# A change to a kernel

A Trainium2 kernel in Tile. Each change is traced through the code before it is run; then its result is given, and at the end why.

## The inputs

From the reference program:

~~~python
D_MODEL = 1024
BATCH = 1
SEQ = 256
DEPTH = 2
N_MIXERS = 2
N_CONV_LAYERS = (DEPTH + 1) // 2
N_MLA_LAYERS = DEPTH // 2
N_DENSE_LAYERS = (DEPTH + 1) // 2
N_MOE_LAYERS = DEPTH // 2
CONV_WIDTH = 3
N_HEADS = 8
QK_NOPE_DIM = 128
QK_ROPE_DIM = 64
QK_HEAD_DIM = QK_NOPE_DIM + QK_ROPE_DIM
V_HEAD_DIM = 128
Q_LORA_RANK = 384
KV_LORA_RANK = 256
ROPE_THETA = 10000.0
Q_BLOCK = 128
D_FF_DENSE = 2816
N_EXPERTS = 8
TOP_K = 2
D_FF_EXPERT = 2048
EPS = 1e-6
DEPTH_2 = 1
CHUNK = 64
MEM_LEN = 256
FOX_HEADS = 8
FOX_HEAD_DIM = 64
FOX_WIDTH = FOX_HEADS * FOX_HEAD_DIM
POOL_WIDTH = D_MODEL - FOX_WIDTH
POOL_WINDOWS = (2, 4, 8, 16)
POOL_GROUPS = len(POOL_WINDOWS)
POOL_GROUP_DIM = POOL_WIDTH // POOL_GROUPS
IN_COLS = 3 * FOX_WIDTH + POOL_WIDTH + FOX_HEADS
MEM_HEADS = 4
MEM_HEAD_DIM = 128
MEM_WIDTH = MEM_HEADS * MEM_HEAD_DIM
D_FF = ((-(-8 * D_MODEL // 3) + 255) // 256) * 256
_drawn_inputs = setup_inputs
def setup_inputs(seed=0):
    out = dict(first_inputs(seed))
    for name, value in second_inputs(seed + 1).items():
        if name != "x":
            out[name + "_2"] = value
    return out
def setup_inputs(seed=0):
    import zlib
    import numpy as np
    out = dict(_drawn_inputs(seed))
    spreads = {}
    factors = {'mla_q_a_norm': 8.0,
     'mla_kv_a_norm': 6.504,
     'mla_q_norm': 8.0,
     'mla_k_norm': 7.701,
     'g_q_fox_2': 6.218,
     'g_k_fox_2': 8.0,
     'g_mem_q_2': 8.0,
     'g_mem_kv_2': 8.0,
     'g_q_mem_2': 8.0,
     'g_k_mem_2': 8.0,
     'g_ffn_2': 8.0}
    for name, (base, spread) in spreads.items():
        noise = np.random.default_rng([zlib.crc32(name.encode()), seed]).standard_normal(out[name].shape)
        drawn = base * np.exp(spread * noise) if base else spread * noise
        out[name] = __import__('jax').numpy.asarray(drawn.astype(out[name].dtype))
    for name, factor in factors.items():
        out[name] = (out[name] * factor).astype(out[name].dtype)
    return out
~~~

## The kernel

This version passes the check below. Parts that the changes do not touch are left out, as marked.

~~~python
import math
from contextlib import ExitStack
import numpy as np
import concourse.bass as bass
import concourse.tile as tile
from concourse import mybir
from concourse.masks import make_identity
from concourse._compat import with_exitstack
F32 = mybir.dt.float32
F32R = mybir.dt.float32r
BF16 = mybir.dt.bfloat16
I32 = mybir.dt.int32
# ... lines 13 to 16 left out
PSUM = bass.MemoryType.PSUM
P = 128
D = 1024
S = 256
NT = S // P
KD = D // P
EPS = 1e-6
FF = 2816
NF = FF // P
NEG = -1e30
NH = 8
NOPE = 128
ROPE = 64
QK = NOPE + ROPE
QL = 384
KVL = 256
NE = 8
FE = 2048
CAP = 128
FH = 8
FD = 64
FW = 512
MH = 4
MD = 128
INV_FREQ = (10000.0 ** (-np.arange(0, ROPE, 2) / ROPE)).astype(np.float32)
TWO_PI = 2 * math.pi
C1 = 6.28125
C2 = float(np.float32(TWO_PI - C1))
C3 = float(np.float32(TWO_PI - C1 - C2))
# ... lines 46 to 52 stand in the diff
CONV_ORDER = ("x00 x01 f1 f2 T x02 f2 x03 f2 f2 f2 C x04 f2 x05 g0 x06 g1 f2 f1 g2 x07 f1 f2 f1 f1 x08 o0 g3 f1 f2 "
    "f1 f1 g4 f2 x09 g5 x10 x11 f2 f1 o1 g6 g7 f2 zp000 f2 zp010 zp100 zp110 f2 zp001 zp011 f1 zr00 zp101 "
    "zr01 zp111 zs00 zs01 zn0 f1 f1 f2 zt zr10 f1 f2 f2 zs10 f1 zr11 f1 f1 zs11 zn1 f1")
FFN_HEAD = ("f1 f2 a00 f2 f1 a10 f2 f1 w a20 f1 f2 a21 a01 a30 f2 a31 f2 a11 f1 f2 f2 f2 f1 f1 f2 A u04 f2 f2 f2 "
    "f1 T f2 u05 f1 f1 f1 o0 o1 f2 f2 f2 f2 o2 f1 f2 f2 u06 f1 f2 u07 f1 f2 f1 f2 f1")
FFN_TAIL = ("f1 zp000 f2 zp010 zp001 zp011 zr00 zs00 f2 zp100 zr01 zs01 zp101 f2 zn0 zr10 f2 zp110 f1 zs10 zp111 "
    "zr11 zt zs11 zn1")
MLA_ORDER = ("b00 B a00 f2 w f2 p a10 a01 b01 c0 f2 f1 a11 f2 b10 c1 L0 b11 h0 L1 f2 h1 k00 l0 k01 f2 k10 l1 f2 "
    "k11 q00 f2 q01 n0 f1 r0 q10 q11 u0 f2 k20 R0 K0 Q0 r1 f1 k21 f1 f2 s00 s01 n1 m0 e0 u1 Q1 d00 q20 "
    "d01 K1 R1 q21 n2 r2 f2 s10 y01 f1 s11 f2 y00 m1 e1 u2 Q2 k30 q30 R2 d10 K2 d11 q31 f2 k31 y11 v0 n3 "
    "s21 y10 r3 s20 m2 f2 e2 u3 f1 Q3 d20 v1 d21 o0 f1 N0 K3 R3 s30 s31 f1 y20 f1 m3 e3 f2 o1 d30 d31 f2 "
    "f1 f1 f1 N1 N2 y30 y21 f2 y31 f1 v3 f1 f2 f2 v2 N3 f1 zp010 N4 f1 zp000 zp011 f1 zp001 zr00 zp110 "
    "zp100 zp101 zr01 zp111 zs00 zs01 zn0 zr10 f1 zs10 zr11 zt zs11 zn1")
ROUTE_ORDER = ("k00 f1 n0 w P0 k01 r0 n1 k10 r1 P1 R k11 K O S f2 f1 G0 f1 G1 f1 B f2")
TAIL_ORDER = ("v00 d00 d01 d10 d20 d11 h0 d21 f2 c00 h1 c10 v01 c11 zs10 f1 f2 f2 f2 zs00 zs11 c01 zs01 zn0 f1 zn1 "
    "v10 f2 zt f2 f2 f2 f1 v11 V f2")
FOX_ORDER = ("w b a000 a010 S00 a001 a100 F0 f1 f2 U00 a011 S01 F1 a101 f2 U01 D a111 S11 a110 a201 a200 S10 a210 "
    "f2 U11 U10 f2 C f2 Q0 V0 a211 f2 K0 f1 Q1 s00 f2 f2 f2 s01 m0 V1 f1 f1 e0 d00 g0 g1 K2 x0 y00 d01 f1 "
    "K1 f2 y01 x1 s11 s10 m1 v0 e1 Q2 d10 d11 f2 f1 f1 g3 f1 y10 g2 y11 s20 s21 v1 K3 f1 m2 f2 Q3 e2 d20 "
    "f2 d21 x3 x2 s30 y20 s31 m3 f2 e3 f1 d30 y21 d31 o0 y31 v2 y30 o1 zp010 f1 f2 v3 zp000 f1 zp001 f1 "
    "zr00 zp011 zp100 zr01 zs00 zs01 f2 zp101 f1 f1 f2 zn0 zr10 zp110 zt zp111 zr11 f2 zs10 zs11 zn1 f1")
MEM_ORDER = ("a00 a10 q0 Q0 w a01 f2 f1 a11 q1 s00 m00 s01 m01 e00 Q1 d00 s10 e01 m10 y00 s11 d01 y01 m11 e10 d10 "
    "v0 e11 y10 zp010 zp000 zp001 d11 f2 zr00 y11 f1 v1 zp011 zp100 zp110 zp101 zr01 zs00 zs01 zn0 f2 zt "
    "zr10 zp111 f1 zr11 zs10 f1 zs11 zn1 f2")
FFN2_HEAD = ("f2 f2 a00 a10 f2 f1 f2 w a20 f2 f1 a01 a21 a11 a30 a31 f1 f1 A f2 u04 f1 f2 f1 T f2 f2 u05 f2 f2 f1 "
    "f2 u06 o0 f2 f2 u07 o1 o2")
FFN2_TAIL = ("zp110 f1 f2 zp010 zp000 zp100 zp111 zp101 zp011 zp001 zr01 zr11 zr10 zr00 f1")
class Chunk:
    def __init__(self, src, cols):
        self.src, self.cols = src, cols
        self.raw = self.hi = self.lo = None
        self.first = self.last = None
# ... lines 85 to 92 stand in the diff
                return h[:, k - k0, s], l[:, k - k0, s]
class Body:
    def __init__(self, ctx, tc, t, out):
        self.ctx, self.tc, self.nc, self.t, self.out = ctx, tc, tc.nc, t, out
        ent = ctx.enter_context
        self.const = ent(tc.tile_pool(name="const", bufs=1))
        self.raw = ent(tc.tile_pool(name="raw", bufs=RAW))
        self.wsp = ent(tc.tile_pool(name="wsp", bufs=WSP))
        self.act = ent(tc.tile_pool(name="act", bufs=1))
        self.ps = ent(tc.tile_pool(name="ps", bufs=1, space=PSUM))
        self.n = 0
        self.steps = []
    def chunk(self, src, cols=2048):
        return Chunk(src, cols)
    def add(self, fn, *chunks, rate=None):
        for c in chunks:
            if c.first is None:
# ... lines 110 to 112 left out
    def run(self):
        order = list(dict.fromkeys(c for _, chunks, _ in self.steps for c in chunks))
        at = {c: i for i, c in enumerate(order)}
        self.loaded = done = need = 0
        def piece():
# ... lines 118 to 122 left out
                c.hi = self.wsp.tile([P, c.cols], F32R, tag="wh", name=f"wh{i}")
                c.lo = self.wsp.tile([P, c.cols], F32R, tag="wl", name=f"wl{i}")
            w = c.cols // PIECES
            w = slice(j * w, (j + 1) * w)
            self.split_to(c.hi[:, w], c.lo[:, w], c.raw[:, w])
            return done + 1
        def fill(n):
            nonlocal done
            for _ in range(n):
# ... lines 132 to 153 left out
        c.raw = self.raw.tile([P, c.cols], F32, tag="raw", name=f"raw{self.loaded}")
# ... lines 155 to 158 left out
    def bank(self, tag="b", dt=F32):
        self.n += 1
        return self.ps.tile([P, 512 if dt == F32 else 1024], dt, tag=tag, name=f"ps{self.n}", bufs=BANKS[tag])
    def buf(self, tag, shape, dt=F32):
        self.n += 1
        return self.act.tile(shape, dt, tag=tag, name=f"{tag}_{self.n}", bufs=TAGS.get(tag, 1 if tag.startswith("row") else 2))
    def split(self, src):
        n = src.shape[-1]
        if n == S:
            both = self.buf("w2", [P, 2, S], F32R)
            hi, lo = both[:, 0], both[:, 1]
        else:
            hi, lo = self.buf("w2", [P, n], F32R), self.buf("w2", [P, n], F32R)
        self.split_to(hi, lo, src)
        return hi, lo
    def split_to(self, hi, lo, src):
        self.nc.scalar.copy(hi, src)
        self.nc.vector.tensor_tensor(lo, src, hi.bitcast(F32), ALU.subtract)
    def mm3(self, ps, a, b, start, stop):
        mm = self.nc.tensor.matmul
# ... lines 179 to 184 stand in the diff
        self.nc.sync.dma_start(r, bass.AP(tensor=v.tensor, offset=v.offset + self.t["off"][name], ap=[[0, P], [1, n]]))
        return r
    def rstd(self, tag, ss, n, width):
        nc = self.nc
        v, r = self.buf(tag + "v", [P, n]), self.buf(tag + "r", [P, n])
        nc.vector.tensor_scalar(v, ss, 1.0 / width, EPS, op0=ALU.mult, op1=ALU.add)
        nc.gpsimd.tensor_tensor(r, v, self.mhalf[:, :n], ALU.pow)
        return r
    def setup(self, gain):
        nc, c = self.nc, self.const
        self.x = c.tile([P, NT, D], F32, name="x")
        for t in range(NT):
            nc.sync.dma_start(self.x[:, t], self.t["x"][t * P:(t + 1) * P])
            if t == 0:
                gain()
        self.ident = c.tile([P, P], F32, name="ident")
        make_identity(nc, self.ident)
        self.mhalf = c.tile([P, 16], F32, name="mhalf")
        nc.gpsimd.memset(self.mhalf, -0.5)
        b = self.bank("t")
        for i in range(WARM):
            nc.tensor.transpose(b[:, i % 4 * P:(i % 4 + 1) * P], self.ident, self.ident)
    def constants(self):
# ... lines 208 to 231 left out
        raw = self.buf("w2", [P, 2, KD, 8])
        nc.scalar.dma_start(raw, self.t["narrow"])
        both = c.tile([P, 2, KD, 16], F32R, name="nboth")
        nc.scalar.copy(both[:, :, :, :8], raw)
        nc.vector.tensor_tensor(both[:, :, :, 8:], raw, both[:, :, :, :8].bitcast(F32), ALU.subtract)
        self.router, self.wf = both[:, 0], both[:, 1]
    def rope_tables(self):
# ... lines 239 to 247 left out
        ang = self.buf("w2", [P, NT, R])
        for t in range(NT):
            nc.vector.tensor_scalar(ang[:, t], fr, posf[:, t:t + 1], None, op0=ALU.mult)
        n = self.buf("w2", [P, NT, R])
        ni = self.buf("w2", [P, NT, R], I32)
# ... lines 253 to 258 left out
        w = self.buf("w2", [P, NT, R])
        a2 = self.buf("w2", [P, NT, R])
# ... lines 261 to 273 left out
    def norm(self, gain, tag="n4"):
        return Norm(self, gain, None, None, tag)
    def closing(self, acc, work, nxt, first):
        chunks = list(dict.fromkeys(c for c, _, _ in work))
        def tile_(t, n, half):
            ts = slice(t * P, (t + 1) * P)
            if (t, n) not in acc:
                acc[t, n] = self.bank()
            for i, (c, r, get) in enumerate(work):
                if c is chunks[half]:
                    w = slice(r * D + n * 512, r * D + (n + 1) * 512)
                    h, l = get()
                    self.mm3(acc[t, n], (h[:, ts], l[:, ts]), c[w], first and i == 0, i == len(work) - 1)
# ... lines 287 to 291 left out
        return {"zp": lambda t, n, half: (lambda: tile_(t, n, half), chunks[half]), "zr": lambda t, n: (lambda: add(t, n),),
                **self.entering(nxt)}
    def entering(self, norm):
        return norm and {"zs": lambda t, n: (lambda: norm.stats(t, n),), "zn": lambda t: (lambda: norm.scale(t),),
                         "zt": lambda: (lambda: norm.turn(0),), "w": lambda: (lambda: norm.turn(1),)} or {}
    def project(self, acc, c, r, part, start):
        for t in range(NT):
            ts = slice(t * P, (t + 1) * P)
            for n in range(2):
                if start:
                    acc[t, n] = self.bank()
                w = slice(r * D + n * 512, r * D + (n + 1) * 512)
                self.mm3(acc[t, n], (part[0][:, ts], part[1][:, ts]), c[w], start, False)
    def conv(self, norm, nxt):
        nc, t_ = self.nc, self.t
        cin = [self.chunk(t_["conv_in"][i]) for i in range(12)]
        cout = [self.chunk(t_["conv_out"][i]) for i in range(4)]
# ... lines 309 to 331 stand in the diff
                self.project(acc, cout[d], r, got.pop(2 * d + r), d == 0 and r == 0)
        closing = self.closing(acc, [(cout[j // 2], j % 2, lambda j=j: got[j]) for j in range(4, 8)], nxt, False)
        self.play(CONV_HEAD, self.entering(norm))
        self.play(CONV_ORDER, {
            "x": lambda i, j: (lambda: features(10 * i + j), cin[10 * i + j]), "g": lambda j: (lambda: gated(j),),
            "o": lambda d: (lambda: out(d), cout[d]), "C": lambda: (self.constants,), "T": lambda: (self.rope_tables,), **closing})
    def ffn(self, norm, gu0, gu, down, nxt, orders):
        nc = self.nc
        c0 = [self.chunk(gu0[i]) for i in range(4)]
        cu = [self.chunk(gu[i]) for i in range(NF - 4)]
        cd = [self.chunk(down[i]) for i in range(NF // 2)]
        acc, got, rows = {}, {}, {}
        def row_part(i, t):
            if i % 2 == 0:
                rows[i // 2, t] = self.bank()
            for kk in range(4):
                k = 4 * (i % 2) + kk
                self.mm3(rows[i // 2, t], norm.xT(k, slice(t * P, (t + 1) * P)), c0[i][kk * 512:(kk + 1) * 512],
                         k == 0, k == KD - 1)
        def rows_act():
            hs = []
            for t in range(NT):
                sg, h = self.buf("w2", [P, 512]), self.buf("w2", [P, 512])
                nc.scalar.activation(sg, rows[0, t], AF.Silu)
                nc.vector.tensor_mul(h, sg, rows[1, t])
                hs.append(h)
            rows["h"] = hs
        def rows_turn():
            th, tl = self.buf("n4", [P, 4, S], F32R), self.buf("n4", [P, 4, S], F32R)
            for t in range(NT):
                b = self.bank("t")
                for k in range(4):
                    nc.tensor.transpose(b[:, k * P:(k + 1) * P], rows["h"][t][:, k * P:(k + 1) * P], self.ident)
                ts = slice(t * P, (t + 1) * P)
                self.split_to(th[:, :, ts], tl[:, :, ts], b.rearrange("p (k m) -> p k m", m=P))
# ... lines 367 to 380 stand in the diff
                self.project(acc, cd[d], r, got.pop(2 * d + r), d == 0 and r == 0)
        d = NF // 2 - 2
        step = self.closing(acc, [(cd[j // 2], j % 2, lambda j=j: got[j]) for j in range(2 * d, NF)], nxt, False)
        step.update({
            "a": lambda i, t: (lambda: row_part(i, t), c0[i]), "w": lambda: (lambda: norm.turn(1),),
            "A": lambda: (rows_act,), "T": lambda: (rows_turn,),
            "u": lambda i, j: (lambda: up(10 * i + j), cu[10 * i + j - 4]), "o": lambda d: (lambda: out(d), cd[d])})
        self.play(orders[0], step)
        for j in range(8, NF):
            self.add(lambda j=j: up(j), cu[j - 4])
            if j % 2 == 1 and j < NF - 1:
                d = (j - 3) // 2
                self.add(lambda d=d: out(d), cd[d])
        self.play(orders[1], step)
    def rows(self, acc, xT, c, k0, kn, cols, t, start, stop):
        if start:
            acc[t] = self.bank()
        for kk in range(kn):
            k = k0 + kk
            self.mm3(acc[t][:, :cols], xT(k, slice(t * P, (t + 1) * P)), c[kk * cols:(kk + 1) * cols],
                     start and kk == 0, stop and kk == kn - 1)
    def causal_scores(self, pairs):
        mm = self.nc.tensor.matmul
        b = self.bank()
        for t, o, d in ((0, b[:, :P], b[:, :P]), (1, b[:, P:384], b[:, 256:384])):
            ts = slice(t * P, (t + 1) * P)
            for i, (q, k) in enumerate(pairs):
                mm(o, lhsT=q[:, ts], rhs=k[:, :(t + 1) * P], start=i == 0, stop=False)
            mm(d, lhsT=self.identb, rhs=self.mask, start=False, stop=True)
        return b
    CUT = (0, slice(0, P)), (1, slice(P, 384))
# ... lines 412 to 417 left out
    def causal_exp(self, d, scale):
# ... lines 419 to 424 left out
        d["p"] = [self.buf("w2", [P, 384]) for _ in range(2)]
# ... lines 426 to 437 left out
    def causal_turn(self, d, h):
        nc = self.nc
        p = d["p"][h]
        b = self.bank("t")
        for c in range(3):
            nc.tensor.transpose(b[:, c * P:(c + 1) * P], p[:, c * P:(c + 1) * P], self.ident)
        pT = d["pT", h] = self.buf("w2", [P, 384])
        nc.scalar.copy(pT, b[:, :384])
    def causal_values(self, o, v, pT):
        mm = self.nc.tensor.matmul
        mm(o, lhsT=v[:, 0], rhs=pT[:, :S], start=True, stop=False)
        mm(o[:, P:], lhsT=v[:, 1], rhs=pT[:, S:], start=False, stop=True)
    def mla(self, norm, nxt, other):
# ... lines 451 to 461 left out
        def prepare():
            g["ch"], g["cl"] = self.buf("c6", [P, 5, S], F32R), self.buf("c6", [P, 5, S], F32R)
            g["kr"], g["ssr"] = self.buf("kr", [P, NT, ROPE]), self.buf("ssr", [P, NT])
        def latent(t, b, n, k0, gain):
            ss, dn, hn = self.buf("lss", [P, 1]), self.buf("q", [P, QL]), self.buf("q", [P, QL])
            nc.scalar.activation(self.buf("w2", [P, QL])[:, :n], b[:, :n], AF.Square, accum_out=ss)
# ... lines 468 to 471 left out
        def kv_latent(t):
            b = acckv[t]
            g["tkv", t] = latent(t, b, KVL, 3, g["kva"])
            nc.scalar.activation(self.buf("w2", [P, QL])[:, :ROPE], b[:, KVL:320], AF.Square,
                                 accum_out=g["ssr"][:, t:t + 1])
            kg = self.buf("kg", [P, 1, ROPE])
            nc.vector.tensor_mul(kg[:, 0], b[:, KVL:320], g["k"][:, NOPE:])
            self.rope(g["kr"][:, t:t + 1, None, :], kg[:, :, None, :], slice(t, t + 1), 1)
        def q_latent(t):
            g["tq", t] = latent(t, accq[t], QL, 0, g["qa"])
        def keys(c, t):
            ch, cl = g["ch"], g["cl"]
            if t == 0:
                st[c] = dict(k=self.buf("q", [P, NT, 2, QK]), v=self.buf("w2", [P, NT, 2, MD]),
                             ss=self.buf("pss", [P, 2, NT, 2]))
            k, v, ss = (st[c][n] for n in ("k", "v", "ss"))
            ts = slice(t * P, (t + 1) * P)
            b = self.bank()
            for i in range(2):
                self.mm3(b, (ch[:, 3 + i, ts], cl[:, 3 + i, ts]), ck[c][i * 512:(i + 1) * 512], i == 0, i == 1)
            bv = b.rearrange("p (h c d) -> p h c d", h=2, c=2)
            for h in range(2):
                nc.scalar.activation(self.buf("e1", [P, NOPE]), bv[:, h, 0], AF.Square, accum_out=ss[:, 1, t, h:h + 1])
            nc.scalar.copy(v[:, t], bv[:, :, 1])
            nc.vector.tensor_mul(k[:, t, :, :NOPE], bv[:, :, 0], g["k"][:, None, :NOPE].to_broadcast([P, 2, NOPE]))
        def queries(c, t):
# ... lines 498 to 501 left out
            ts = slice(t * P, (t + 1) * P)
            b = self.bank()
            for i in range(3):
                self.mm3(b[:, :384], (ch[:, i, ts], cl[:, i, ts]), cq[c][i * 384:(i + 1) * 384], i == 0, i == 2)
            bv = b[:, :384].rearrange("p (h d) -> p h d", d=QK)
            for h in range(2):
                nc.scalar.activation(self.buf("e1", [P, QK]), bv[:, h], AF.Square, accum_out=ss[:, 0, t, h:h + 1])
            nc.vector.tensor_mul(q[:, t], bv, g["q"][:, None, :].to_broadcast([P, 2, QK]))
        def norms(c):
            ss = st[c]["ss"]
            nc.vector.tensor_add(ss[:, 1], ss[:, 1], g["ssr"][:, :, None].to_broadcast([P, NT, 2]))
            st[c]["r"] = self.rstd("p", ss.rearrange("p a t h -> p (a t h)"), 8, QK)
        def rotate(c):
            d = st[c]
            qr, kr2 = self.buf("e1", [P, NT, 2, ROPE]), self.buf("e1", [P, NT, 2, ROPE])
            self.rope(qr, d["q"][:, :, :, NOPE:], slice(0, NT), 2)
            d["rope"] = qr, kr2
        def unit(c):
# ... lines 520 to 522 left out
            nc.vector.tensor_mul(d["rope"][1], g["kr"][:, :, None, :].to_broadcast([P, NT, 2, ROPE]),
                                 rk[:, :, :, None].to_broadcast([P, NT, 2, ROPE]))
            nc.vector.tensor_mul(k[:, :, :, :NOPE], k[:, :, :, :NOPE],
                                 rk[:, :, :, None].to_broadcast([P, NT, 2, NOPE]))
            rq = self.buf("prq", [P, 4])
            nc.vector.tensor_scalar(rq, r[:, :4], QK ** -0.5, None, op0=ALU.mult)
            d["rq"] = rq.rearrange("p (t h) -> p t h", h=2)
        def turn(c, w):
            d = st[c]
            b = self.bank("t")
            for i in range(2):
                for t in range(NT):
                    src = d["rope"][i][:, t].rearrange("p h d -> p (h d)") if w == "r" else d[w][:, t, i, :NOPE]
                    nc.tensor.transpose(b[:, i * S + t * P:i * S + (t + 1) * P], src, self.ident)
            o = d[w + "T"] = self.buf("w2", [P, 2, S])
            (nc.vector.tensor_copy if w == "q" else nc.scalar.copy)(o.rearrange("p h s -> p (h s)"), b)
        def scores(c, h):
            d = st[c]
            rs = slice(h * ROPE, (h + 1) * ROPE)
            d["b", h] = self.causal_scores([(d["qT"][:, h], d["kT"][:, h]), (d["rT"][rs, 0], d["rT"][rs, 1])])
# ... lines 543 to 549 stand in the diff
            hs = slice(2 * c, 2 * c + 2)
            self.split_to(g["oh"][:, hs], g["ol"][:, hs], o.rearrange("p (h s) -> p h s", s=S))
        def out(c):
            for r in range(2):
                self.project(acc, co[c], r, (g["oh"][:, 2 * c + r], g["ol"][:, 2 * c + r]), c == 0 and r == 0)
        step = self.closing(acc, [(co[j // 2], j % 2, lambda j=j: (g["oh"][:, j], g["ol"][:, j])) for j in range(4, 8)], nxt,
                            False)
        step.update({
            "a": lambda i, t: (lambda: self.rows(acckv, norm.xT, ca[i], 4 * i, 4, 320, t, i == 0, i == 1), ca[i]),
            "b": lambda i, t: (lambda: self.rows(accq, norm.xT, cb[i], 4 * i, 4, 384, t, i == 0, i == 1), cb[i]),
            "B": lambda: (begin,), "w": lambda: (lambda: norm.turn(1),), "p": lambda: (prepare,),
            "c": lambda t: (lambda: kv_latent(t),), "L": lambda t: (lambda: g["tkv", t](),),
            "h": lambda t: (lambda: q_latent(t),), "l": lambda t: (lambda: g["tq", t](),),
            "k": lambda c, t: (lambda: keys(c, t), ck[c]), "q": lambda c, t: (lambda: queries(c, t), cq[c]),
            "n": lambda c: (lambda: norms(c),), "r": lambda c: (lambda: rotate(c),), "u": lambda c: (lambda: unit(c),),
            "R": lambda c: (lambda: turn(c, "r"),), "Q": lambda c: (lambda: turn(c, "q"),),
            "K": lambda c: (lambda: turn(c, "k"),), "s": lambda c, h: (lambda: scores(c, h),),
# ... lines 567 to 572 left out
    def transposed(self, src, nk, xh, xl, t):
        b = self.bank("t")
        for k in range(nk):
            self.nc.tensor.transpose(b[:, k * P:(k + 1) * P], src[:, k * P:(k + 1) * P], self.ident)
        ts = slice(t * P, (t + 1) * P)
        self.split_to(xh[:, :nk, ts], xl[:, :nk, ts], b[:, :nk * P].rearrange("p (k m) -> p k m", m=P))
    def rope(self, dst, src, ts, nh):
# ... lines 580 to 583 left out
        tmp = self.buf("e1", [P, nt, nh, ROPE])
# ... lines 585 to 588 left out
    def moe(self, norm, nxt, other):
        nc, t_ = self.nc, self.t
        g = {}
        def parts(t):
            if t == 0:
                g["rh"], g["rl"] = self.buf("c6", [P, NT, D], F32R), self.buf("c6", [P, NT, D], F32R)
            self.split_to(g["rh"][:, t], g["rl"][:, t], norm.h[t])
        def narrow(t):
            ts = slice(t * P, (t + 1) * P)
            b = self.bank()
            for k in range(KD):
                xh, xl = norm.xT(k, ts)
                nc.tensor.matmul(b[:, :16], lhsT=xh, rhs=self.router[:, k], start=k == 0, stop=False)
                nc.tensor.matmul(b[:, :8], lhsT=xl, rhs=self.router[:, k, :8], start=False, stop=k == KD - 1)
            return b
        def route(t):
# ... lines 605 to 608 left out
            l2, l, p, m, s = (self.buf("r" + n, [P, NE]) for n in ("l2", "l", "p", "mx", "s"))
            nc.scalar.copy(l2, b[:, 8:16])
# ... lines 611 to 624 left out
        def rank():
            mask = g["mask"]
            b = self.bank()
            mm = nc.tensor.matmul
            mm(b[:, 0:8], lhsT=self.striu, rhs=mask[:, 0], start=True, stop=True)
            mm(b[:, 8:16], lhsT=self.onesb, rhs=mask[:, 0], start=True, stop=False)
            mm(b[:, 8:16], lhsT=self.striu, rhs=mask[:, 1], start=False, stop=True)
            mm(b[:, 16:24], lhsT=self.onesb, rhs=mask[:, 0], start=True, stop=False)
            mm(b[:, 16:24], lhsT=self.onesb, rhs=mask[:, 1], start=False, stop=True)
# ... lines 634 to 641 left out
        def overflow():
            most = nc.values_load(g["cnt"][0:1, 0:1], min_val=0, max_val=S)
            with self.tc.If(most > CAP):
                pos2 = self.buf("rpos2", [P, NT, NE])
                nc.vector.tensor_scalar(pos2, g["pos"], -float(CAP), None, op0=ALU.add)
# ... lines 647 to 649 left out
        step = {
            "n": lambda t: (lambda: g.update({("l", t): narrow(t)}),), "w": lambda: (lambda: norm.turn(1),),
# ... lines 652 to 658 left out
    def fox(self, norm, nxt):
# ... lines 660 to 672 left out
        def forget(t):
            ts = slice(t * P, (t + 1) * P)
            b = self.bank("t")
            for k in range(KD):
                xh, xl = norm.xT(k, ts)
                nc.tensor.matmul(b[:, :16], lhsT=xh, rhs=self.wf[:, k], start=k == 0, stop=False)
                nc.tensor.matmul(b[:, :8], lhsT=xl, rhs=self.wf[:, k, :8], start=False, stop=k == KD - 1)
            f2 = self.buf("f2", [P, FH])
            nc.vector.tensor_add(f2, g["bf"], b[:, 8:16])
            nc.vector.tensor_add(g["f"][:, t], f2, b[:, :8])
# ... lines 683 to 690 left out
        def sums():
            lf = g["lf"]
            b = self.bank("t")
# ... lines 694 to 703 left out
        def proj(i, ci, t):
            self.rows(acs[i], norm.xT, cin[2 * i + ci], 4 * ci, 4, FW, t, ci == 0, ci == 1)
        def square(i, t):
            av = acs[i][t].rearrange("p (h d) -> p h d", d=FD)
            sq, ss = self.buf("w2", [P, FH, FD]), self.buf("fss", [P, FH])
            qg = g["qg", i, t] = self.buf("w2", [P, FH, FD])
# ... lines 710 to 716 left out
        def vals(t):
            if t == 0:
                g["v"] = self.buf("n4", [P, NT, FW])
            nc.scalar.copy(g["v"][:, t], acs[2][t])
        def pooled(q):
            c = cpin[q // 2]
            if q == 0:
                g["zh"], g["zl"] = self.buf("n4", [P, 4, S], F32R), self.buf("n4", [P, 4, S], F32R)
            pb = self.bank("t")[:, :S]
            for i in range(KD):
                w = slice((q % 2 * KD + i) * P, (q % 2 * KD + i + 1) * P)
                self.mm3(pb, c[w], norm.xT(i), i == 0, i == KD - 1)
            win = 2 << q
            a = self.buf("e1", [P, 16 + S])
            nc.gpsimd.memset(a[:, :16], 0.0)
            nc.scalar.copy(a[:, 16:], pb)
            s, step = a, 1
            while step < win:
                n = self.buf("e1", [P, 16 + S])
# ... lines 736 to 739 left out
            m, e = self.buf("e1", [P, S]), self.buf("pe", [P, 16])
# ... lines 741 to 744 left out
        def mapped(q):
            ob = self.bank("t")[:, :S]
            self.mm3(ob, cpool[q * P:(q + 1) * P], g.pop(("m", q)), True, True)
            o = self.buf("e1", [P, S])
            nc.scalar.activation(o, ob, AF.Copy, scale=self.cols[:, 24 + q:25 + q])
            self.split_to(g["zh"][:, q], g["zl"][:, q], o)
        def turn(hp, i):
            b = self.bank("t")
# ... lines 753 to 755 left out
            d = g["T", hp, i] = self.buf("w2", [P, 2, S])
            (nc.scalar.copy if i else nc.vector.tensor_copy)(d[:W].rearrange("p h s -> p (h s)"), b[:W])
        def scores(hp, h):
            st.setdefault(hp, {})["b", h] = self.causal_scores([tuple(g["T", hp, i][:W, h] for i in range(2))])
        def values(hp):
            if hp == 0:
                g["fh"], g["fl"] = self.buf("c6", [P, 4, S], F32R), self.buf("c6", [P, 4, S], F32R)
            o = self.bank("t")
            d = st.pop(hp)
            for h in range(2):
                oo = o[:, h * S:(h + 1) * S]
                self.causal_values(oo, g["v"][:, :, hp * P:(hp + 1) * P], d["pT", h])
                ps = slice(h * FD, (h + 1) * FD)
                self.split_to(g["fh"][ps, hp], g["fl"][ps, hp], oo[ps])
# ... lines 770 to 775 left out
        step.update({
            "b": lambda: (begin,),
            "a": lambda i, ci, t: (lambda: proj(i, ci, t), cin[2 * i + ci]), "w": lambda: (lambda: norm.turn(1),),
            "S": lambda i, t: (lambda: square(i, t),), "U": lambda i, t: (lambda: unit(i, t),),
            "F": lambda t: (lambda: forget(t),), "D": lambda: (decay,), "C": lambda: (sums,), "V": lambda t: (lambda: vals(t),),
# ... lines 781 to 788 left out
    def mem_norm(self):
        nc = self.nc
        rows = [None] * NT
        def load(t):
            rows[t] = self.buf("n4", [P, D])
            nc.sync.dma_start(rows[t], self.t["mem"][t * P:(t + 1) * P])
        pieces = [(0, 3, "q"), (3, 3, "q"), (6, 2, "mx")]
        return Norm(self, "g_mem_kv", rows, pieces, "n4"), load
    def mem_rows(self, acc, out, gain, t):
        nc = self.nc
        if gain is None:
            nc.scalar.copy(out[:, t].rearrange("p h d -> p (h d)"), acc[t])
            return
        av = acc[t].rearrange("p (h d) -> p h d", d=MD)
        sq, ss, qg = self.buf("w2", [P, MH, MD]), self.buf("mss", [P, MH]), self.buf("w2", [P, MH, MD])
# ... lines 804 to 808 left out
    def mem_turn(self, src, tag):
        nc = self.nc
        d = self.buf(tag, [P, MH, S])
        for hp in range(2):
            b = self.bank("t")
# ... lines 814 to 816 left out
            (nc.vector.tensor_copy if hp else nc.scalar.copy)(d[:, 2 * hp:2 * hp + 2].rearrange("p h s -> p (h s)"), b)
        return d
    def mem(self, norm, nxt):
# ... lines 820 to 831 left out
        def query(t):
            av = aq[t].rearrange("p (h d) -> p h d", d=MD)
            ss, q = self.buf("mss", [P, MH]), self.buf("w2", [P, MH, MD])
            nc.vector.tensor_mul(q, av, g["q"][:, None, :].to_broadcast([P, MH, MD]))
            for h in range(MH):
                nc.scalar.activation(self.buf("e1", [P, MD]), av[:, h], AF.Square, accum_out=ss[:, h:h + 1])
            g["qr", t], g["r", t] = q, self.rstd("m", ss, MH, MD)
        def qturn(t):
            if t == 0:
                g["qT"] = self.buf("n4", [P, MH, S])
            b = self.bank("t")
# ... lines 843 to 845 left out
        def scores(t, c):
            b = g["b", t, c] = self.bank()
# ... lines 848 to 855 left out
        def exp(t, c):
# ... lines 857 to 861 left out
            p, b = self.buf("w2", [P, 2, S]), g.pop(("b", t, c))
            for i in range(2):
                h = slice(2 * c + i, 2 * c + i + 1)
# ... lines 865 to 872 left out
        def pturn(t, c):
            p = g.pop(("p", t, c))
            b = self.bank("t")
# ... lines 876 to 878 left out
            pT = g["pT", t, c] = self.buf("w2", [P, NT, 2, P])
            nc.scalar.copy(pT.rearrange("p i h m -> p (i h m)"), b)
        def values(t):
            if t == 0:
                g["oh"], g["ol"] = self.buf("c6", [P, MH, S], F32R), self.buf("c6", [P, MH, S], F32R)
            o = self.bank("t")
# ... lines 885 to 888 left out
            ts = slice(t * P, (t + 1) * P)
            self.split_to(g["oh"][:, :, ts], g["ol"][:, :, ts], o.rearrange("p (h m) -> p h m", m=P))
        def rows():
# ... lines 892 to 894 left out
            mn.g = self.row("g_mem_kv", D, "n4")
# ... lines 896 to 899 left out
        def project(ac, c, i, t):
            self.rows(ac, mn.xT, c[i], 4 * i, 4, 512, t, i == 0, i == 1)
        def kout():
            g["kr"] = self.buf("vm", [P, NT, MH, MD])
            for t in range(NT):
                self.mem_rows(ak, g["kr"], g["k"], t)
        def vout():
            g["v"] = self.buf("vm", [P, NT, MH, MD])
            for t in range(NT):
                self.mem_rows(av, g["v"], None, t)
        def kturn():
            g["kT"] = self.mem_turn(g["kr"], "mk")
# ... lines 912 to 917 left out
        def main():
            step = self.closing(acc, [(co[j // 2], j % 2, lambda j=j: (g["oh"][:, j], g["ol"][:, j])) for j in range(4)], nxt, True)
            step.update({
                "a": lambda i, t: (lambda: self.rows(aq, norm.xT, cq[i], 4 * i, 4, 512, t, i == 0, i == 1), cq[i]),
                "w": lambda: (lambda: norm.turn(1),), "q": lambda t: (lambda: query(t),), "Q": lambda t: (lambda: qturn(t),),
# ... lines 923 to 927 left out
class Norm:
    def __init__(self, body, gain, x, pieces, tag):
        self.b, self.name, self.x, self.tag = body, gain, x, tag
        self.cut = pieces or [(0, 4, "x8"), (4, 4, "x8")]
        self.whole = pieces is None
        self.h, self.ss, self.g = {}, {}, None
    def gain(self):
        self.g = self.b.row(self.name, D, "g4")
    def rows(self, t):
        return self.x[t] if self.x else self.b.x[:, t]
    def stats(self, t, n):
        b = self.b
        if n == 0:
            self.ss[t] = b.buf("nss", [P, 2])
        b.nc.scalar.activation(b.buf("w2", [P, 512]), self.rows(t)[:, n * 512:(n + 1) * 512], AF.Square,
                               accum_out=self.ss[t][:, n:n + 1])
    def scale(self, t):
        b, nc = self.b, self.b.nc
        ss = self.ss[t]
        v, w, r = (b.buf(n, [P, 1]) for n in ("nv", "nw", "nr"))
        nc.vector.tensor_add(v, ss[:, 0:1], ss[:, 1:2])
        nc.vector.tensor_scalar(w, v, 1.0 / D, EPS, op0=ALU.mult, op1=ALU.add)
        nc.gpsimd.tensor_tensor(r, w, b.mhalf[:, :1], ALU.pow)
        h = self.h[t] = b.buf(self.tag, [P, D])
        for n in range(2):
            s = slice(n * 512, (n + 1) * 512)
            nc.vector.scalar_tensor_tensor(h[:, s], self.rows(t)[:, s], r, self.g[:, s], op0=ALU.mult, op1=ALU.mult)
    def turn(self, t):
# ... lines 956 to 967 stand in the diff
    def __init__(self, sel, tiles):
        self.sel, self.tiles = sel, tiles
        self.per, self.n = tiles[0][0], sel.shape[2]
    def at(self, k):
        _, h, l = self.tiles[k // self.per]
        return h, l, k % self.per
    def of(self, i):
        def parts(k):
            h, l, k = self.at(k)
            return h[:, k, i], l[:, k, i]
        return parts
class Experts:
    def __init__(self, body, g, chunks):
        self.b, self.g, self.chunks = body, g, chunks
        self.backs = {}
    def select(self, experts):
        b, nc = self.b, self.b.nc
        n = len(experts)
        sel = b.buf("sel", [P, NT, n, CAP], F32R)
        for i, e in enumerate(experts):
            for t in range(NT):
                nc.vector.tensor_scalar(sel[:, t, i], b.iota, self.g["pos"][:, t, e:e + 1], None, op0=ALU.is_equal)
        per = KD // n
        return Gathered(sel, [(per, *(b.buf("n4", [P, per, n, CAP], F32R) for _ in range(2))) for _ in range(n)])
    def gather(self, a, j):
        b, nc = self.b, self.b.nc
        ps = b.bank("t")
        w, per = a.n * CAP, 4 // a.n
        for q in range(per):
            ks = slice((j * per + q) * P, (j * per + q + 1) * P)
            todo = [(self.g[r][:, t, ks], a.sel[:, t]) for t in range(NT) for r in ("rh", "rl")]
            for i, (rows, sel) in enumerate(todo):
                nc.tensor.matmul(ps[:, q * w:(q + 1) * w], lhsT=rows, rhs=sel.rearrange("p i m -> p (i m)"),
                                 start=i == 0, stop=i == len(todo) - 1)
        h, l, k = a.at(j * per)
        b.split_to(h[:, k:k + per], l[:, k:k + per], ps.rearrange("p (k i m) -> p k i m", i=a.n, m=CAP))
    def back(self, a, i):
        b, nc = self.b, self.b.nc
        ps = b.bank("t")
        for t in range(NT):
            nc.tensor.transpose(ps[:, t * P:(t + 1) * P], a.sel[:, t, i].bitcast(F32), b.ident)
        back = b.buf("e1", [P, S], F32R)
        nc.scalar.copy(back, ps[:, :S])
        return back
    def product(self, acc, c, k0, a, n_k, ns=(0, 1)):
        for kk in range(2):
            k = k0 + kk
            for n in ns:
                w = slice(kk * D + n * 512, kk * D + (n + 1) * 512)
                self.b.mm3(acc[n], a(k), c[w], k == 0, k == n_k - 1)
    def act(self, g, u, to=None):
        b, nc = self.b, self.b.nc
        h = []
        for n in range(2):
            sg, hn = [w[:, n] for w in to] if to else [b.buf("w2", [P, 512]) for _ in range(2)]
            nc.scalar.activation(sg, g[n], AF.Silu)
            nc.vector.tensor_mul(hn, sg, u[n])
            h.append(hn)
        return h
    def turn(self, h, th, tl, k0, n):
        b, nc = self.b, self.b.nc
        ps = b.bank("t")
        for k in range(4):
            nc.tensor.transpose(ps[:, k * P:(k + 1) * P], h[n][:, k * P:(k + 1) * P], b.ident)
        ks = slice(k0 + 4 * n, k0 + 4 * n + 4)
        b.split_to(th[:, ks], tl[:, ks], ps.rearrange("p (k m) -> p k m", m=P))
    def combine(self, e, ys, back, t, n):
        b, nc = self.b, self.b.nc
        ps = b.bank("t")
        bt = back[:, t * P:(t + 1) * P]
        nc.tensor.matmul(ps, lhsT=bt, rhs=ys[n][0], start=True, stop=False)
        nc.tensor.matmul(ps, lhsT=bt, rhs=ys[n][1], start=False, stop=True)
        xs = b.x[:, t, n * 512:(n + 1) * 512]
        nc.vector.scalar_tensor_tensor(xs, ps, self.g["gate"][:, t, e:e + 1], xs, op0=ALU.mult, op1=ALU.add)
    def two(self):
        return [self.b.bank(), self.b.bank()]
    def first(self):
        self.next = self.select((0, 1))
    def plan(self, nxt, other):
        b = self.b
        s = {}
# ... lines 1049 to 1055 stand in the diff
                th, tl = s["th"], s["tl"]
                s["t"] = lambda k: (th[:, k], tl[:, k])
            if i % 4 == 0 and i < 20:
                s["acc"] = self.two()
                s["gu"] = s.get("gu", [])[-1:] + [s["acc"]]
            if i < 16:
                self.product(s["acc"], c, 2 * (i % 4), s["a"], KD)
            else:
                self.product(s["acc"], c, 2 * (i - 16), s["t"], FE // P, ns)
        def side(e, i):
            if e and 1 <= i <= 4:
                self.combine(*s["late"], (i - 1) % 2, (i - 1) // 2)
            if i in (7, 15):
                s["h"] = self.act(*s["gu"])
            if i in (9, 10):
                self.turn(s["h"], s["th"], s["tl"], 0, i - 9)
            if i in (17, 18):
                self.turn(s["h"], s["th"], s["tl"], 8, i - 17)
# ... lines 1074 to 1098 left out
        if other:
            step.update(v=lambda i, t: other[f"v{i}{t}"], V=lambda: other["vout"])
        b.play(TAIL_ORDER, step)
        if not nxt:
            for t in range(NT):
                b.add(lambda t=t: b.nc.sync.dma_start(b.out[t * P:(t + 1) * P], b.x[:, t]))
    def slow(self):
        b, nc = self.b, self.b.nc
        for e in range(NE):
            def product(acc, at, a, n_k):
                for k in range(n_k):
                    for n in range(2):
                        w = slice(k % 2 * D + n * 512, k % 2 * D + (n + 1) * 512)
                        raw = b.buf("w2", [P, 512])
                        nc.sync.dma_start(raw, b.t["moe"][24 * e + at + k // 2][:, w])
                        b.mm3(acc[n], a(k), b.split(raw), k == 0, k == n_k - 1)
            sel = self.select((e,))
# ... lines 1116 to 1122 stand in the diff
                product(u, 8 * half + 4, sel.of(0), KD)
                h = self.act(g, u, [b.buf("n4", [P, 2, 512]) for _ in range(2)])
                for n in range(2):
                    self.turn(h, th, tl, 8 * half, n)
            y = self.two()
            product(y, 16, lambda k: (th[:, k], tl[:, k]), FE // P)
            hi, lo = (b.buf("n4", [P, 2, 512], F32R) for _ in range(2))
            for n in range(2):
                b.split_to(hi[:, n], lo[:, n], y[n])
            for t in range(NT):
                for n in range(2):
                    self.combine(e, [(hi[:, n], lo[:, n]) for n in range(2)], back, t, n)
def run_body(ctx, tc, t, out, upto):
    b = Body(ctx, tc, t, out)
    ctx.enter_context(tc.manual_schedule())
    names = ["norm_mix0", "norm_ffn0", "norm_mix1", "norm_ffn1", "g_mix", "g_mem_q", "g_ffn"]
    norms = [b.norm(n) for n in names[:upto]] + [None]
# ... lines 1140 to 1164 left out
def pack(i):
# ... lines 1166 to 1168 left out
    rows, at = [], 0
# ... lines 1170 to 1185 left out
    cols[:, 0:24] = i["conv_w"][0].reshape(3, KD, P).transpose(2, 1, 0).reshape(P, 24)
    cols[:, 24:28] = i["pool_scale_2"][0].reshape(4, P).T
    a["cols"] = cols
    ft = feature_tiles(i["conv_w_in"][0])
    order = [f for j in range(KD) for f in (KD + j, 2 * KD + j, j)]
# ... lines 1191 to 1207 left out
    a["moe"] = np.concatenate([c for e in range(NE) for c in (
        cols_moving(mg[e], 2, 0, D), cols_moving(mu[e], 2, 0, D),
        cols_moving(mg[e], 2, D, FE), cols_moving(mu[e], 2, D, FE), cols_moving(md[e], 2))])
# ... lines 1211 to 1215 left out
    a["narrow"] = np.ascontiguousarray(narrow.reshape(2, KD, P, 8).transpose(2, 0, 1, 3))
# ... lines 1217 to 1223 left out
    g2 = i["w_gate_up_2"][0]
    gate_up("gu2", g2[:, :FF], g2[:, FF:])
# ... lines 1226 to 1244 left out
~~~

## The check

Each version is built for the chip and then run in the instruction-level simulator with its race detector on. The run must end, and the outputs must be finite and agree with the reference within bounds. A version can fail by a data race, a semaphore race, a deadlock, NaN or inf, wrong values, a read of memory that it has not written, or a refusal by the build. The simulator fills memory that was never written with NaN and refuses most reads of bytes that still belong to an earlier tile. Tile gives a tile its slot at its first write; tiles of one tag take their slots in the order in which the code first writes them, while other ready work may be reordered; a deadlock over slots is found when the kernel is built. The race detector takes semaphore waits and drains, with what follows from them, as order. Queue order serves between TensorE's matmuls and transposes, except in the row-tile case below; on another engine it does not order a compute instruction's write after an earlier compute instruction's read, whatever the distance. It also counts as data races, when nothing orders them, two engines on one PSUM bank and 32-partition quadrant, reads included; two matmuls from different row tiles of one tiling mode into one bank and quadrant; and two Pool instructions in which different Q7 cores both read or both write the same 16 partitions, the cores being counted from each operand's start partition. A wait on an engine's compute instruction covers its earlier compute instructions. Most reads of SBUF or PSUM bytes last written under another tensor's name are refused, padding included.

## Change 1, to the kernel above

~~~diff
--- before.py
+++ after.py
@@ -46,7 +46,7 @@
 RAW, WSP = 4, 3
 PIECES = 2
 AHEAD = 2, 2
-TAGS = dict(x8=2, n4=4, g4=1, c6=2, e1=6, q=4, w2=11, mk=1, vm=1, sel=2, mx=2, kr=1, ssr=1)
+TAGS = dict(x8=1, n4=4, g4=1, c6=2, e1=6, q=4, w2=11, mk=1, vm=1, sel=2, mx=2, kr=1, ssr=1)
 BANKS = dict(b=6, t=2)
 WARM = 26
 CONV_HEAD = ("zs00 zs01 zn0 zs10 zt f1 zs11 zn1 w")
@@ -85,8 +85,9 @@
     def __getitem__(self, s):
         return self.hi[:, s], self.lo[:, s]
 class Parts:
-    def __init__(self, pieces):
+    def __init__(self, pieces, both=None):
         self.pieces = pieces
+        self.both = both
     def __call__(self, k, s=slice(0, S)):
         for k0, n, h, l in self.pieces:
             if k0 <= k < k0 + n:
@@ -179,6 +180,21 @@
         mm(ps, lhsT=a[0], rhs=b[0], start=start, stop=False)
         mm(ps, lhsT=a[1], rhs=b[0], start=False, stop=False)
         mm(ps, lhsT=a[0], rhs=b[1], start=False, stop=stop)
+    def wide(self, ps, w, xT):
+        mm = self.nc.tensor.matmul
+        for k in range(KD):
+            x = xT.both[:, k].rearrange("p c s -> p (c s)")
+            h, l = w(k)
+            if k < KD - 1:
+                mm(ps, lhsT=h, rhs=x, start=k == 0, stop=False)
+            mm(ps[:, :S], lhsT=l, rhs=x[:, :S], start=False, stop=False)
+            if k == KD - 1:
+                mm(ps, lhsT=h, rhs=x, start=False, stop=True)
+    def halves(self, ps):
+        o = self.buf("e1", [P, S])
+        self.nc.scalar.copy(o, ps[:, S:])
+        self.nc.vector.tensor_add(o, o, ps[:, :S])
+        return o
     def row(self, name, n, tag=None):
         r = self.buf(tag or "row" + name, [P, n])
         v = self.t["rows"]
@@ -309,23 +325,20 @@
         feat, got, acc = {}, {}, {}
         def features(i):
             c = cin[i]
-            b = self.bank("b" if i % 3 != 1 else "t")
             for h in range(2):
-                o = feat[2 * i + h] = b[:, h * S:(h + 1) * S]
-                for k in range(KD):
-                    w = slice((h * KD + k) * P, (h * KD + k + 1) * P)
-                    self.mm3(o, c[w], norm.xT(k), k == 0, k == KD - 1)
+                o = feat[2 * i + h] = self.bank("t" if h else "b")
+                self.wide(o, lambda k: c[(h * KD + k) * P:(h * KD + k + 1) * P], norm.xT)
         def gated(j):
             oc, ou, ob = (feat.pop(3 * j + i) for i in range(3))
             cw = self.cols[:, 0:24].rearrange("p (j w) -> p j w", w=3)
-            cs, v, y, z = (self.buf("e1", [P, n]) for n in (S, S + 2, S, S))
-            nc.scalar.copy(cs, oc)
+            cs, us = self.halves(oc), self.halves(ou)
+            v, y, z = (self.buf("e1", [P, n]) for n in (S + 2, S, S))
             nc.gpsimd.memset(v[:, :2], 0.0)
-            nc.vector.tensor_mul(v[:, 2:], cs, ou)
+            nc.vector.tensor_mul(v[:, 2:], cs, us)
             nc.vector.tensor_scalar(y, v[:, :S], cw[:, j, 0:1], None, op0=ALU.mult)
             for q in (1, 2):
                 nc.vector.scalar_tensor_tensor(y, v[:, q:q + S], cw[:, j, q:q + 1], y, op0=ALU.mult, op1=ALU.add)
-            nc.vector.tensor_mul(z, y, ob)
+            nc.vector.tensor_mul(z, y, self.halves(ob))
             got[j] = self.split(z)
         def out(d):
             for r in range(2):
@@ -367,14 +380,12 @@
             for k in range(4):
                 got[k] = th[:, k], tl[:, k]
         def up(j):
-            b = self.bank()
+            b = [self.bank("t" if j % 2 else "b") for _ in range(2)]
             for i in range(2):
-                for k in range(KD):
-                    w = slice((i * KD + k) * P, (i * KD + k + 1) * P)
-                    self.mm3(b[:, i * S:(i + 1) * S], cu[j - 4][w], norm.xT(k), k == 0, k == KD - 1)
+                self.wide(b[i], lambda k: cu[j - 4][(i * KD + k) * P:(i * KD + k + 1) * P], norm.xT)
             sg, h = self.buf("e1", [P, S]), self.buf("e1", [P, S])
-            nc.scalar.activation(sg, b[:, :S], AF.Silu)
-            nc.vector.tensor_mul(h, sg, b[:, S:])
+            nc.scalar.activation(sg, self.halves(b[0]), AF.Silu)
+            nc.vector.tensor_mul(h, sg, self.halves(b[1]))
             got[j] = self.split(h)
         def out(d):
             for r in range(2):
@@ -543,7 +554,8 @@
         def values(c):
             d = st.pop(c)
             if c == 0:
-                g["oh"], g["ol"] = self.buf("x8", [P, NH, S], F32R), self.buf("x8", [P, NH, S], F32R)
+                o = self.buf("x8", [P, 2, NH, S], F32R)
+                g["oh"], g["ol"] = o[:, 0], o[:, 1]
             o = self.bank("t")
             for h in range(2):
                 self.causal_values(o[:, h * S:(h + 1) * S], d["v"][:, :, h], d["pT", h])
@@ -956,12 +968,13 @@
         b, nc = self.b, self.b.nc
         if t == 0:
             if self.whole:
-                h, l = b.buf("x8", [P, KD, S], F32R), b.buf("x8", [P, KD, S], F32R)
+                both = b.buf("x8", [P, KD, 2, S], F32R)
+                h, l = both[:, :, 0], both[:, :, 1]
                 self.pieces = [(k0, n, h[:, k0:k0 + n], l[:, k0:k0 + n]) for k0, n, _ in self.cut]
             else:
                 self.pieces = [(k0, n, b.buf(tag, [P, n, S], F32R), b.buf(tag, [P, n, S], F32R))
                                for k0, n, tag in self.cut]
-            self.xT = Parts(self.pieces)
+            self.xT = Parts(self.pieces, both if self.whole else None)
         for k0, n, h, l in self.pieces:
             b.transposed(self.h[t][:, k0 * P:(k0 + n) * P], n, h, l, t)
 class Gathered:
@@ -1049,7 +1062,8 @@
         def work(e, i, ns=(0, 1)):
             c = self.chunks[24 * e + i]
             if i == 0:
-                s["th"], s["tl"] = (b.buf("x8", [P, FE // P, CAP], F32R) for _ in range(2))
+                both = b.buf("x8", [P, 2, FE // P, CAP], F32R)
+                s["th"], s["tl"] = both[:, 0], both[:, 1]
                 if e % 2 == 0:
                     s["pair"] = self.next
                 s["a"] = s["pair"].of(e % 2)
@@ -1116,7 +1130,8 @@
             for j in range(2):
                 self.gather(sel, j)
             back = self.back(sel, 0)
-            th, tl = (b.buf("x8", [P, FE // P, CAP], F32R) for _ in range(2))
+            both = b.buf("x8", [P, 2, FE // P, CAP], F32R)
+            th, tl = both[:, 0], both[:, 1]
             for half in range(2):
                 g, u = self.two(), self.two()
                 product(g, 8 * half, sel.of(0), KD)
~~~

### Trace

1. The diff, hunk by hunk:
 - `TAGS`: `x8` goes from two slots to one.
 - `Parts`: it gains an optional `both`.
 - `wide`, `halves`: `wide` fills a whole bank [P, 512] from moving operand `both[:, k]`; `halves` reads `ps[:, S:]`, then `ps[:, :S]`, into an `e1` tile.
 - `features`: one bank per half chunk, tag `b` for h = 0 and `t` for h = 1. Formerly one bank per chunk, `t` only when i % 3 == 1.
 - `gated`: three `halves` calls.
 - `up`: two banks, `t` for odd j and `b` for even j.
 - MLA `values`, `Norm.turn`, expert `th`/`tl` (main and slow): each pair becomes one `x8` tile with two views.
 - `CONV_ORDER`, `FFN_HEAD` and `BANKS = dict(b=6, t=2)` are unchanged.

2. Arithmetic of `wide`. At k = 0, `mm(ps, lhsT=h, rhs=x, start=True)` covers 512 columns with x = [xh | xl]. Then `ps[:, :S]` receives l·xh. For k = 1..6 both accumulate. At k = 7 the l·xh product comes first and the full-width product carries `stop=True`. The left half holds h·xh + l·xh and the right half h·xl: the three products of `mm3`. The first matmul clears and writes the whole bank, so later partial writes accumulate, as the Trainium skill's PSUM page describes. 512 fp32 columns are exactly one bank. Closed.

3. Operands of `wide`. `both` is [P, KD, 2, S]; `both[:, k]` is [P, 2, 256] and flattens to contiguous [P, 512]. `transposed` writes `xh[:, :nk, ts]` through views of the same tile, for t = 0 and 1, before the projections. `norm(...)` passes `pieces=None`, so `self.whole` is true and `both` is set for conv and ffn. The lambda reads h or i during the same trip. Closed.

4. `halves`. ScalarE reads `ps[:, S:]` into o; VectorE then reads o and `ps[:, :S]`. Could the two reads meet in one bank? The VectorE add takes o as input, so it follows the ScalarE copy. It has one PSUM input and one SBUF input, which is legal. Closed.

5. `x8` with one slot. Old: 2 × 8 × 256 × 4 = 16384 bytes per partition; new: 1 × 8 × 2 × 256 × 4 = 16384. No growth. Does a new first write come before the old tile's last read? In conv, `zt` stands after `x11` and `zp111`. In MLA, `v0` comes after `a11` and `b11`, the last users of `xT`, and `zt` follows `zp111`. In `FFN_TAIL`, `zt` follows `zp111`. Fox holds its attention outputs and mem its outputs in `c6`, and Fox's pooled half is in `n4`. For the experts, `th` is written from i = 9 and is read by products with i ≥ 16 of the same expert. The place of `slow` in the order is partly left out. No inversion is visible.

6. `up`. The two banks are consumed in the same call. With even j, two `b` slots are needed beside at most the four `acc` banks opened by `project`: 4 + 2 = 6. With j odd, two `t` slots are needed. In `FFN_HEAD`, `u04` follows `A`, which consumes the row banks. The two `e1` results of `halves` join sg and h: four of six. Closed.

7. `e1` in `gated`: cs, us, v, y, z and `halves(ob)` make six tiles against six slots. The sixth is read together with y to write z, and nothing later in the call needs a seventh. Closed on the count.

8. Banks of `features`. Question: do the live `feat` tiles fit in `t=2`? `features(i)` writes feat[2i] in `b` and feat[2i+1] in `t`; they stay live until `gated` pops and reads them. `gated(0)` reads feats 0, 1, 2; `gated(1)` reads 3, 4, 5. `CONV_ORDER` writes `x00 x01 ... x02 ... x03 ... x04 ... x05 g0 x06 g1`.
 - x00: feat0 in b slot 1, feat1 in t slot 1.
 - x01: feat2 in b slot 2, feat3 in t slot 2.
 - x02: feat4 in b slot 3; feat5 is the third `t` tile.
 - Up to x05: `b` holds 0, 2, 4, 6, 8, 10, exactly six; `t` would hold 1, 3, 5, 7, 9, 11, six against two.
 Before the change, chunks 0, 2, 3, 5 took four `b` banks and chunks 1, 4 two `t` banks, so it fitted.

9. What frees feat5's slot? It needs feat1 released, and feat1's only readers are in `g0`, written after `x05`. `run_body` enters `tc.manual_schedule()`, so the hand-written order is evidently meant to be the issue order. Under it, the PE stands at the first matmul of x02's second half.

10. Can ScalarE and VectorE reach `g0` meanwhile? Before `g0` they have the splits of chunks 3, 4 and 5 in `wh`/`wl`, with `WSP = 3`. Chunk 5 takes chunk 2's slot, and chunk 2 is read by the x02 matmuls, including the blocked half. The split of chunk 5 must precede `x05`, hence `g0`. So the split waits for x02, x02 waits for `g0`, and `g0` stands behind the split. The cycle closes on two tags.

11. Could reordering save it? By data alone, `g0` needs only x00, x01 and `cols`, so a scheduler free to lift `g0` past the splits and past x02..x05 would break the cycle. The printed scheduling mode and the order strings argue against that freedom; the lines of `play` and `run` that might bear on it are left out. In program order, the third `t` tile asks for a slot whose release is not yet issued, which the build finds.

12. Weighing. Arithmetic, views, operands and `x8` hold on what is printed. The decisive fault is step 8: six live `t` banks against two, with the releasing reader after the blocked writer. It is met in the first conv layer, before any output, so the forecast is a slot deadlock found at build.

Verdict before the run: it deadlocks (chance of passing: 9 in 100).

### Result

The version deadlocked.

~~~text
DeadlockException: Deadlock detected!
Tile ps34_328 (needed by I-329, InstMatmult from kernel.py::189) is waiting for a slot of tag 't' of pool 'ps' (bufs=2); all of that tag's slots are held by ps24_204, ps26_246.
Tile wh5_389 (needed by I-391, InstTensorCopy from kernel.py::176) is waiting for a slot of tag 'wh' of pool 'wsp' (bufs=3); all of that tag's slots are held by wh2_263, wh3_269, wh4_347.
Tile raw9_397 (needed by I-398, InstDMACopy from kernel.py::158) is waiting for a slot of tag 'raw' of pool 'raw' (bufs=4); all of that tag's slots are held by raw5_227, raw6_273, raw7_351, raw8_393.
If the tiles on a line above must be live at the same time, raise bufs= for their tag or give some of them another tag.
  line 1256, in kernel: with tile.TileContext(nc) as tc:
~~~

## Trying a fix

Step 8 found this: ps34 is x02's second `t` bank, and ps24 and ps26 are the held feat1 and feat3; wh5 and raw9 are the weight queue behind it. A repair must empty each bank inside `features`, since twelve features are live before `g0`, against eight banks.

~~~diff
--- before.py
+++ after.py
@@ -191,6 +191,6 @@
             if k == KD - 1:
                 mm(ps, lhsT=h, rhs=x, start=False, stop=True)
-    def halves(self, ps):
-        o = self.buf("e1", [P, S])
+    def halves(self, ps, o=None):
+        o = self.buf("e1", [P, S]) if o is None else o
         self.nc.scalar.copy(o, ps[:, S:])
         self.nc.vector.tensor_add(o, o, ps[:, :S])
@@ -327,17 +327,20 @@
             c = cin[i]
             for h in range(2):
-                o = feat[2 * i + h] = self.bank("t" if h else "b")
-                self.wide(o, lambda k: c[(h * KD + k) * P:(h * KD + k + 1) * P], norm.xT)
+                n = 2 * i + h
+                if n % 3 == 0:
+                    feat["q"] = self.buf("q", [P, 3, S])
+                ps = self.bank("t" if h else "b")
+                self.wide(ps, lambda k: c[(h * KD + k) * P:(h * KD + k + 1) * P], norm.xT)
+                feat[n] = self.halves(ps, feat["q"][:, n % 3])
         def gated(j):
             oc, ou, ob = (feat.pop(3 * j + i) for i in range(3))
             cw = self.cols[:, 0:24].rearrange("p (j w) -> p j w", w=3)
-            cs, us = self.halves(oc), self.halves(ou)
             v, y, z = (self.buf("e1", [P, n]) for n in (S + 2, S, S))
             nc.gpsimd.memset(v[:, :2], 0.0)
-            nc.vector.tensor_mul(v[:, 2:], cs, us)
+            nc.vector.tensor_mul(v[:, 2:], oc, ou)
             nc.vector.tensor_scalar(y, v[:, :S], cw[:, j, 0:1], None, op0=ALU.mult)
             for q in (1, 2):
                 nc.vector.scalar_tensor_tensor(y, v[:, q:q + S], cw[:, j, q:q + 1], y, op0=ALU.mult, op1=ALU.add)
-            nc.vector.tensor_mul(z, y, self.halves(ob))
+            nc.vector.tensor_mul(z, y, ob)
             got[j] = self.split(z)
         def out(d):
~~~

Each bank is now released within its own half of `features`. A `q` tile holds three features in 3072 bytes, the size of MLA's largest printed `q` tile, so no space is added. Chunks 0 to 5 fill four `q` tiles, exactly four slots; `g0` frees one for x06 and `g1` one for x07. The remaining risk is a `q` user in left-out lines, or a later fault in the feed-forward or expert layers that this deadlock hid. Chance of passing: 80 in 100.

The patched version passed the check.

The pass confirms that six `b` and two `t` banks suffice once `halves` empties each one into a `q` tile; it tests no hunk alone, and the patched version was not run on a chip. `ps34` is x02's second bank and its only one of tag `t`, not a second `t` bank of x02. "A repair must empty each bank" is too strong: `CONV_ORDER` is printed, and `g0` needs only x00, x01 and `cols`, so writing `C` and `g0` earlier, with the later `g` steps moved up too, was another possible repair. The patch cures the fault; `wide` and `x8=1` stay, four `q` slots are taken.

## Why change 1 failed

The deciding rule is this: a tile takes its slot at its first write, and the slot is free again only after the last use of the tile that held it. Before the change one bank held both halves of a chunk, so the six chunks written before `g0` took four of the six `b` banks and both `t` banks. One bank per half asks for six of each under the same written order: `b` just fits, and `t` runs out at its third tile. `g0` could not release one meanwhile, because the split of chunk 5, written before it, waits for the `wh` slot of chunk 2, which x02's blocked matmuls still have to read.

On a chip. The build stops while the instructions are being ordered, so no program exists and nothing reaches a chip.

The trace in hindsight. The forecast before the run was right. Step 8 decided it: "six live `t` banks against two" is its count as step 12 repeats it. Step 10 named the second link, "Chunk 5 takes chunk 2's slot", and the message bears it out; the printed `raw` line is a follower. Steps 9 and 11 rested on left-out lines of `play` and `run` and on a reading of `manual_schedule`; the result settles that `g0` was not lifted past the splits. Step 5's doubt over `slow` is settled for the check by the patched version, which keeps `x8=1`. Its pass also bears out step 6: `up` is unchanged, and its pairs of banks fit.

To carry over. When a change gives each result its own PSUM bank, recount the live tiles of each tag along the whole written order, each tile from its first write to its last use. Where a tile finds no free slot, check whether the use that would release one stands behind work that needs a slot the blocked instruction keeps in use.
